# A change to a kernel

A Trainium2 kernel in raw Bass. Each change is traced through the code before it is run; then its result is given, and at the end why.

## The inputs

From the reference program:

~~~python
D_MODEL = 1024
BATCH = 1
SEQ = 512
DEPTH = 2
GRID_W = 64
CTX_LEN = 256
N_MIXERS = 2
GLA_HEADS = 4
GLA_DK = D_MODEL // 2
GLA_DV = D_MODEL
GLA_HEAD_K = GLA_DK // GLA_HEADS
GLA_HEAD_V = GLA_DV // GLA_HEADS
GLA_GATE_RANK = 16
GLA_TAU = 16.0
GLA_CHUNK = 64
LRU_WIDTH = D_MODEL
LRU_BLOCKS = 4
LRU_BLOCK = LRU_WIDTH // LRU_BLOCKS
LRU_C = 8.0
CONV_W = 4
CONV_LEFT = 2
FFN_HIDDEN = -(-8 * D_MODEL // (3 * 256)) * 256
EPS = 1e-6
kernel_name = "hybrid_gla_rglru_prefix_dit"
_drawn_inputs = setup_inputs
def setup_inputs(seed: int = 0) -> dict:
    key = jax.random.key(seed)
    ks = list(jax.random.split(key, 32))
    n_gla = (DEPTH + 1) // 2
    n_lru = DEPTH // 2
    D = D_MODEL
    nrm = lambda k, shape, s: jax.random.normal(k, shape, jnp.float32) * s
    u_a = jax.random.uniform(ks[21], (n_lru, 2, LRU_WIDTH), jnp.float32, 0.9, 0.999)
    s_root = u_a ** (1.0 / LRU_C)
    return {
        'x': nrm(ks[0], (BATCH, SEQ, D), 1.0),
        'c': nrm(ks[1], (BATCH, D), 1.0),
        'ctx': nrm(ks[2], (BATCH, CTX_LEN, D), 1.0),
        'c_ctx': nrm(ks[3], (D,), 1.0),
        'norm_mix_g': 1.0 + nrm(ks[4], (DEPTH, D), 0.1),
        'norm_ffn_g': 1.0 + nrm(ks[5], (DEPTH, D), 0.1),
        'w_mod': nrm(ks[6], (DEPTH, D, 6 * D), D ** -0.5),
        'b_mod': nrm(ks[7], (DEPTH, 6 * D), 0.02),
        'gla_w_in': nrm(ks[8], (n_gla, D, 2 * GLA_DK + 2 * GLA_DV), D ** -0.5),
        'gla_gate_w1': nrm(ks[9], (n_gla, 2, D, GLA_GATE_RANK), D ** -0.5),
        'gla_gate_w2': nrm(ks[10], (n_gla, 2, GLA_GATE_RANK, GLA_DK), GLA_GATE_RANK ** -0.5),
        'gla_gate_b': nrm(ks[11], (n_gla, 2, GLA_DK), 0.5),
        'gla_head_norm_g': 1.0 + nrm(ks[12], (n_gla, GLA_HEAD_V), 0.1),
        'gla_w_out': nrm(ks[13], (n_gla, GLA_DV, D), GLA_DV ** -0.5),
        'lru_w_in': nrm(ks[14], (n_lru, D, 2 * LRU_WIDTH), D ** -0.5),
        'lru_conv_w': nrm(ks[15], (n_lru, CONV_W, LRU_WIDTH), CONV_W ** -0.5),
        'lru_conv_b': nrm(ks[16], (n_lru, LRU_WIDTH), 0.02),
        'lru_gate_a_w': nrm(ks[17], (n_lru, 2, LRU_BLOCKS, LRU_BLOCK, LRU_BLOCK), LRU_BLOCK ** -0.5),
        'lru_gate_a_b': nrm(ks[18], (n_lru, 2, LRU_WIDTH), 0.1),
        'lru_gate_x_w': nrm(ks[19], (n_lru, 2, LRU_BLOCKS, LRU_BLOCK, LRU_BLOCK), LRU_BLOCK ** -0.5),
        'lru_gate_x_b': nrm(ks[20], (n_lru, 2, LRU_WIDTH), 0.1),
        'lru_lambda': jnp.log(s_root) - jnp.log1p(-s_root),
        'lru_w_out': nrm(ks[22], (n_lru, LRU_WIDTH, D), LRU_WIDTH ** -0.5),
        'ffn_w1': nrm(ks[23], (DEPTH, D, FFN_HIDDEN), D ** -0.5),
        'ffn_w3': nrm(ks[24], (DEPTH, D, FFN_HIDDEN), D ** -0.5),
        'ffn_w2': nrm(ks[25], (DEPTH, FFN_HIDDEN, D), FFN_HIDDEN ** -0.5),
        'final_norm_g': 1.0 + nrm(ks[26], (D,), 0.1),
    }
def setup_inputs(seed=0):
    import zlib
    import numpy as np
    out = dict(_drawn_inputs(seed))
    spreads = {}
    factors = {'lru_gate_a_b': 4.921}
    for name, (base, spread) in spreads.items():
        noise = np.random.default_rng([zlib.crc32(name.encode()), seed]).standard_normal(out[name].shape)
        drawn = base * np.exp(spread * noise) if base else spread * noise
        out[name] = __import__('jax').numpy.asarray(drawn.astype(out[name].dtype))
    for name, factor in factors.items():
        out[name] = (out[name] * factor).astype(out[name].dtype)
    return out
~~~

## The kernel

This version passes the check below. Parts that the changes do not touch are left out, as marked.

~~~python
from contextlib import ExitStack
import concourse.bass as bass
from concourse import mybir
P = 128
F32 = mybir.dt.float32
F32R = mybir.dt.float32r
BF16 = mybir.dt.bfloat16
I32 = mybir.dt.int32
ALU = mybir.AluOpType
ACT = mybir.ActivationFunctionType
LAT, CTX = 512, 256
TOK = LAT + CTX
D = 1024
KT = D // P
HEADS = 4
CHUNK = 64
NCH = TOK // CHUNK
TT = TOK // P
# ... lines 19 to 22 left out
ROWS = LAT // GRID_W
FFN = 2816
FT = FFN // P
FFN_PARTS = [(0, 8), (8, 8), (16, 6)]
# ... lines 27 to 29 left out
BOTH = [(0, 0, LAT), (1, LAT, CTX)]
ONLY_LAT = [(0, 0, LAT)]
BLOCKS = 4
def duo_table():
    begun = [("turn", i) for i in range(4)] + [("stat", 0), "tlow"]
    ended = list(begun)
    def add(*names):
# ... lines 37 to 46 stand in the diff
        begun += [("g", h)] + [("u", h, g) for g in range(4)]
        ended += [("u", h, 0), ("u", h, 1), ("u", h, 2), ("g", h), ("u", h, 3)]
    add(("o", HEADS - 1))
    begun += [("out", 0, 0), ("ot", HEADS - 1)]
    ended += [("ot", HEADS - 1), ("out", 0, 0)]
    add(*[("out", 0, n) for n in range(1, 4)])
    def ffn(layer):
        for part, (first, n) in enumerate(FFN_PARTS):
# ... lines 55 to 60 left out
    for n in range(BLOCKS):
        add(("ly", n))
        if n < BLOCKS - 1:
            add(("lu", n + 1))
        add(*[("lg", n, g) for g in range(4)])
    add(*[("out", 1, n) for n in range(4)], ("stat", 3))
    ffn(1)
    add(*[("fin", t) for t in range(4)])
# ... lines 69 to 75 stand in the diff
    assert len(begun) == len(ended) == len(table)
    return table
def chunk_table():
    names = ["gate1"]
    for h in range(HEADS):
        names += [("qk", h), ("v", h), ("g", h)]
# ... lines 82 to 84 left out
        for part, (first, n) in enumerate(FFN_PARTS):
# ... lines 86 to 97 left out
SEC_FIRST = [1, 0]
SEC_HEAD = 2
V_BMOD, V_NMIX, V_NFFN = 0, 96, 112
V_C, V_GB, V_HN, V_CW, V_CB, V_BA, V_BX, V_LAM, V_END = 0, 16, 24, 26, 58, 66, 82, 98, 114
class Steps:
    def __init__(self, eng, sem):
        self.eng, self.sem, self.k = eng, sem, 0
    def mark(self, ins):
        ins.then_inc(self.sem, 1)
        self.k += 1
# ... lines 108 to 112 left out
def build(nc, x, c, ctx_in, c_ctx, norm_mix_g, norm_ffn_g, w_mod, b_mod, gla_w_in, gla_gate_w1, gla_gate_w2,
# ... lines 114 to 116 left out
    with es:
# ... lines 118 to 123 left out
        def place(name, shape, dt, offset):
            return nc.alloc_sbuf_tensor_at(name, shape, dt, offset=offset)
        KB = 1024
        X_AT, A_AT, H_AT = region(24 * KB), region(48 * KB), region(48 * KB)
        W_AT, M_AT, T_AT = region(48 * KB), region(8 * KB), region(24 * KB)
# ... lines 129 to 133 left out
        xres = place("xres", [P, KT, TOK], F32, X_AT)
        a_hi = place("a_hi", [P, KT, TOK], F32R, A_AT)
        a_lo = place("a_lo", [P, KT, TOK], F32R, A_AT + 24 * KB)
        h_hi = place("h_hi", [P, 8, TOK], F32R, H_AT)
        h_lo = place("h_lo", [P, 8, TOK], F32R, H_AT + 24 * KB)
        raw = [place(f"raw{b}", [P, 8, 256], F32, W_AT + 8 * KB * b) for b in range(2)]
        w_hi = [place(f"w_hi{b}", [P, 8, 256], F32R, W_AT + 8 * KB * (2 + b)) for b in range(2)]
# ... lines 141 to 150 stand in the diff
        normed = [place(f"normed{b}", [P, TOK], F32, T_AT + 18 * KB + 3 * KB * b) for b in range(2)]
        o_all = place("o_all", [P, 8, TOK], F32, H_AT)
        t_low = place("t_low", [64, TOK], F32, H_AT + 18 * KB)
        gate2 = place("gate2", [64, 2, P], F32, H_AT + 22 * KB)
        states = place("states", [P, 22, 256], F32, H_AT + 24 * KB)
        k_end = place("k_end", [P, 2, TOK], F32, H_AT + (24 + 16) * KB)
# ... lines 157 to 164 left out
        gate = place("gate", [P, 2, TOK], F32, T_AT)
# ... lines 166 to 183 left out
        ident = small("ident", [P, P])
# ... lines 185 to 187 left out
        vec = small("vec", [P, 2, P])
        cs = small("cs", [P, KT, 32])
        pick = small("pick", [P, 2])
        mod = small("mod", [P, 2 * 6, KT, 2])
# ... lines 192 to 199 left out
        o_rms = small("o_rms", [P, 3, 8])
        duo_psum = [es.enter_context(nc.psum_tensor(f"duo{b}", [P, 3, 512], F32)) for b in range(2)]
        vec_psum = es.enter_context(nc.psum_tensor("vec_psum", [P, 512], F32))
        mod_psum = es.enter_context(nc.psum_tensor("mod_psum", [P, 512], F32))
# ... lines 204 to 211 stand in the diff
        mod_loaded = [sem(f"mod_loaded{b}") for b in range(2)]
        mod_used, mod_rowed, mod_turned, mod_ready = (sem("mod_used"), sem("mod_rowed"), sem("mod_turned"),
                                                      sem("mod_ready"))
        gate2_zeroed, gate2_loaded = sem("gate2_zeroed"), sem("gate2_loaded")
        duo_done = sem("duo_done")
        duo_moved = [sem(f"duo_moved{b}") for b in range(2)]
        act_step, dve_step = sem("act_step"), sem("dve_step")
        token_summed, rooted, diag_ready = sem("token_summed"), sem("rooted"), sem("diag_ready")
        squared, summed, scaled, hi_split, a_ready = (sem("squared"), sem("summed"), sem("scaled"),
                                                      sem("hi_split"), sem("a_ready"))
        z_logged, cum_ready, exps_ready = sem("z_logged"), sem("cum_ready"), sem("exps_ready")
        o_scale_ready, gated = sem("o_scale_ready"), sem("gated")
        hid_ready, att_ready = sem("hid_ready"), sem("att_ready")
        scans_added, fifth_state = sem("scans_added"), sem("fifth_state")
        early_hi, early_split = sem("early_hi"), sem("early_split")
        conv_done, u_ready, a_sq, factor, root, scanned, lruc_ready = (
            sem("conv_done"), sem("u_ready"), sem("a_sq"), sem("factor"), sem("root"), sem("scanned"),
            sem("lruc_ready"))
        u_rounded = sem("u_rounded")
        y_rooted, final_g_loaded, stored = sem("y_rooted"), sem("final_g_loaded"), sem("stored")
        l_exp, l_w = sem("l_exp"), sem("l_w")
        DUO, CH = duo_table(), chunk_table()
        def duo(name):
            return duo_psum[DUO[name][0]]
# ... lines 236 to 240 left out
        def wait_done(eng, name):
            eng.wait_ge(duo_done, DUO[name][2] + 1)
        def wait_moved(eng, name):
            eng.wait_ge(duo_moved[DUO[name][0]], DUO[name][1] + 1)
        def moved(ins, name):
            ins.then_inc(duo_moved[DUO[name][0]], 1)
        def sec_buffer(s, h):
            return sec_rows[1 if s > 6 or (s, h) == (6, 1) else 0]
        TURNED = slice(256, 272)
# ... lines 250 to 252 left out
        def _(sp):
            def load(name, first, second):
                ch = CH[name]
                if ch >= 2:
                    sp.wait_ge(lo_ready, 4 * (ch - 1))
                for dst, src in (first, second):
                    sp.dma_start(dst, src).then_inc(raw_loaded[ch % 2], 16)
            def columns(name, w, col, rows=8):
                r = raw[CH[name] % 2]
                v = w.rearrange("(k p) n -> p k n", p=P)
                m = rows // 2
                load(name, (r[:, 0:m], v[:, 0:m, bass.ds(col, 256)]), (r[:, m:rows], v[:, m:rows, bass.ds(col, 256)]))
            def mod_pieces(s, *pieces):
                v = w_mod[s // 6].rearrange("(k p) n -> p k n", p=P)
                for p in pieces:
# ... lines 268 to 297 stand in the diff
            qk = gla_w_in[0, :, 0:2 * LAT].rearrange("(k p) (s n) -> p k s n", p=P, s=2)
            def qk_load(h):
                r = raw[CH[("qk", h)] % 2]
                load(("qk", h), (r[:, :, 0:P], qk[:, :, 0, bass.ds(h * P, P)]),
                     (r[:, :, P:2 * P], qk[:, :, 1, bass.ds(h * P, P)]))
            def v_load(h):
                columns(("v", h), gla_w_in[0], 2 * LAT + 256 * h)
            def g_load(h):
                columns(("g", h), gla_w_in[0], 2 * LAT + D + 256 * h)
            def gate2_load(h):
                for d in range(2):
# ... lines 309 to 317 stand in the diff
                if h < HEADS - 1:
                    wait_done(sp, ("gate", h))
                    gate2_load(h + 1)
# ... lines 321 to 327 stand in the diff
                    columns(("out", 0, 1), gla_w_out[0], 256)
                mod_pieces(s, 2, 3)
                if h < HEADS - 1:
                    g_load(h + 1)
                mod_pieces(s, 4, 5, 6, 7)
# ... lines 333 to 410 left out
        def _(pe):
            def duo_wait(name):
                slot, use, _ = DUO[name]
                if use:
                    pe.wait_ge(duo_moved[slot], use)
            def done(ins):
                ins.then_inc(duo_done, 1)
            def chunk_wait(name):
                pe.wait_ge(hi_ready, CH[name] + 1)
                pe.wait_ge(lo_ready, 4 * (CH[name] + 1))
            def tile_out(ps, t, part, n):
                return ps[:, t, 0:n] if part == 0 else ps[:, 2, t * CTX:t * CTX + n]
            def tile_row(chunk, name, parts, act_hi, act_lo, rows, k, t, k0=0, begin=None):
                ps, hi, lo = duo(name), w_hi[CH[chunk] % 2], w_lo[CH[chunk] % 2]
                last = k == rows - 1
                wh, wl = hi[:, k0 + k, t * P:(t + 1) * P], lo[:, k0 + k, t * P:(t + 1) * P]
                for part, s, n in parts:
                    opens = k == 0 and (begin is None or begin or part == 0)
                    pe.matmul(tile_out(ps, t, part, n), wh, act_hi[:, k, s:s + n], start=opens, stop=False,
                              skip_group_check=True)
                for part, s, n in parts:
                    pe.matmul(tile_out(ps, t, part, n), wh, act_lo[:, k, s:s + n], start=False, stop=False,
                              skip_group_check=True)
                for part, s, n in parts:
                    mm = pe.matmul(tile_out(ps, t, part, n), wl, act_hi[:, k, s:s + n], start=False, stop=last,
                                   skip_group_check=True)
                return mm
# ... lines 438 to 444 left out
            def tile_pair(chunk, name, parts, act_hi, act_lo, rows=8, ready=None, cols=(0, 1), k0=0):
                chunk_wait(chunk)
                duo_wait(name)
                if ready is not None and len(cols) == 2:
                    done(tile_rows(chunk, name, parts, act_hi, act_lo, range(rows), rows, ready))
                    return
                for t in cols:
                    for k in range(rows):
                        if ready is not None:
                            ready(k)
                        mm = tile_row(chunk, name, parts, act_hi, act_lo, rows, k, t, k0)
                done(mm)
            def a_wait(key):
                return lambda k: pe.wait_ge(a_ready, A_READY[key] + k + 1)
# ... lines 459 to 467 left out
            def mod_piece(s, p):
                if p in (0, 4):
                    pe.wait_ge(mod_rowed, 2 * s + p // 4)
                pe.wait_ge(mod_loaded[p % 2], 16 * (4 * (s - SEC_HEAD) + p // 2 + 1))
# ... lines 472 to 476 left out
                mm.then_inc(mod_used, 1)
            def mod_slot(*pieces):
                for s, p in pieces:
                    mod_piece(s, p)
            def turn(s, h):
                pe.wait_ge(mod_rowed, 2 * s + h + 1)
                if h == 0:
                    pe.wait_ge(mod_ready, s)
                for p in range(4):
                    c0 = TURNED.start + 8 * h + 2 * p
                    mm = pe.matmul(vec_psum[:, c0:c0 + 2], sec_buffer(s, h)[:, p * P:(p + 1) * P], pick[:], start=True,
                                   stop=True, skip_group_check=True)
                mm.then_inc(mod_turned, 1)
            def token_sums(n, parts):
                q = ("stat", n)
                pe.wait_ge(summed, SUMMED[n])
                duo_wait(q)
                for t in range((parts[-1][1] + parts[-1][2]) // P):
                    mm = pe.matmul(duo(q)[:, 1, 2 * t:2 * t + 2], sqsum[:, t * P:(t + 1) * P], ones[:, 0:2], start=True,
                                   stop=True, skip_group_check=True)
                mm.then_inc(token_summed, 1)
            def spread(n, parts):
                q = ("stat", n)
                pe.wait_ge(diag_ready, n + 1)
                for part, s, w in parts:
# ... lines 502 to 538 stand in the diff
                    for tau in range(TT):
                        dst = (duo(q)[:, t, tau * P:(tau + 1) * P] if tau < 4
# ... lines 541 to 548 stand in the diff
                pe.wait_ge(gate2_loaded, 32 * h + 32)
                duo_wait(q)
                for d in range(2):
                    for part, s, n in BOTH:
                        mm = pe.matmul(tile_out(duo(q), d, part, n), gate2[:, d], t_low[:, s:s + n], start=True,
                                       stop=True, skip_group_check=True)
                done(mm)
            def v_matmuls(h):
                chunk_wait(("v", h))
                q = ("v", h)
                duo_wait(q)
                hi, lo = w_hi[CH[q] % 2], w_lo[CH[q] % 2]
                for tau in range(TT):
                    dst = duo(q)[:, tau // 2, (tau % 2) * 256:(tau % 2) * 256 + 256]
                    for k in range(KT):
                        ah, al = a_hi[:, k, tau * P:(tau + 1) * P], a_lo[:, k, tau * P:(tau + 1) * P]
                        pe.matmul(dst, ah, hi[:, k], start=k == 0, stop=False, skip_group_check=True)
                        pe.matmul(dst, ah, lo[:, k], start=False, stop=False, skip_group_check=True)
                        mm = pe.matmul(dst, al, hi[:, k], start=False, stop=k == KT - 1, skip_group_check=True)
                done(mm)
            def k_turns(h):
                q = ("kt", h)
                wait_moved(pe, ("qk", h))
                duo_wait(q)
# ... lines 573 to 598 left out
            def o_matmuls(h):
# ... lines 600 to 602 left out
                duo_wait(q)
# ... lines 604 to 606 left out
                for tau in range(TT):
                    for d in range(2):
                        for c in range(2):
                            n = 2 * tau + c
                            s = STATE_BEFORE[d][n]
                            if s is not None:
                                mm = pe.matmul(flat(q)[CHUNK * c:CHUNK * (c + 1), tau * 256:(tau + 1) * 256],
# ... lines 614 to 616 left out
            def o_turns(h):
                q = ("ot", h)
                wait_moved(pe, ("o", h))
                duo_wait(q)
                for v in range(2):
                    for tau in range(TT):
                        mm = pe.transpose(flat(q)[:, v * TOK + tau * P:v * TOK + (tau + 1) * P],
                                          o_tok[:, tau, v * P:(v + 1) * P], ident[:])
                done(mm)
            for h in range(HEADS):
                s = SEC_HEAD + h
                gate_matmuls(h)
# ... lines 629 to 639 stand in the diff
                mod_slot((s, 2), (s, 3))
                att_matmuls(h)
                chunk_wait(("g", h))
                duo_wait(("g", h))
                for g in range(4):
                    mm = tile_rows(("g", h), ("g", h), BOTH, a_hi, a_lo, (2 * g, 2 * g + 1))
                    if g == 3:
                        done(mm)
                    if g == 0:
                        wait_moved(pe, ("v", h))
                        wait_moved(pe, ("kt", h))
# ... lines 651 to 655 left out
            def project_out(layer, parts):
                for n in range(4):
                    name = ("out", layer, n)
                    if layer == 0 and n == 0:
                        chunk_wait(name)
                        duo_wait(name)
                        ready = split_wait(0)
# ... lines 663 to 665 left out
                    else:
                        tile_pair(name, name, parts, a_hi, a_lo,
                                  ready=split_wait(layer) if n == 0 else None)
# ... lines 669 to 716 left out
        def _(act):
            steps = Steps(act, act_step)
            def high(name, q_before=None, cols=256, rows=8):
                ch = CH[name]
                b = ch % 2
                act.wait_ge(raw_loaded[b], 32 * (ch // 2 + 1))
                if q_before is not None:
                    wait_done(act, q_before)
                act.activation(w_hi[b][:, 0:rows, 0:cols], raw[b][:, 0:rows, 0:cols], ACT.Copy).then_inc(hi_ready, 1)
            def part_psum(q, part):
                ps = duo(q)
                return ps[:, 0:2, :] if part == 0 else ps[:, 2, :].rearrange("p (t n) -> p t n", t=2)
            def tile_psum(q, t, part):
                ps = duo(q)
# ... lines 731 to 736 left out
            def prep(layer, which, parts):
                n = 2 * layer + which
                q = ("stat", n)
                act.wait_ge(token_summed, n + 1)
                tiles = (parts[-1][1] + parts[-1][2]) // P
                act.activation(rms[:, 0, 0:tiles], duo(q)[:, 1, 0:2 * tiles:2],
# ... lines 743 to 751 stand in the diff
                        if part == 0 and (layer, which) == (1, 0):
                            dst = dst.rearrange("p (c r) -> p r c", r=ROWS)
                            src = src.rearrange("p (r c) -> p r c", r=ROWS)
                        ins = act.activation(dst, src, ACT.Identity, bias=mod[:, sec, m, part:part + 1])
                    ins.then_inc(hi_split, 1)
            def row_copy(s, h):
# ... lines 758 to 792 stand in the diff
                for tau in range(TT):
                    steps.mark(act.activation(o_tok[:, tau], flat(("o", h))[:, tau * 256:(tau + 1) * 256], ACT.Square,
                                              accum_out=o_rms[:, 0, tau:tau + 1]))
                steps.wait()
                steps.link(act.activation(o_rms[:, 1, 0:TT], o_rms[:, 0, 0:TT], ACT.Ln, bias=eps[:, 0:1],
                                          scale=1.0 / 256))
                act.activation(o_rms[:, 2, 0:TT], o_rms[:, 1, 0:TT], ACT.Exp, scale=-0.5).then_inc(o_scale_ready, 1)
# ... lines 800 to 975 left out
        def _(dve):
            steps = Steps(dve, dve_step)
            def part_psum(q, part):
                ps = duo(q)
                return ps[:, 0:2, :] if part == 0 else ps[:, 2, :].rearrange("p (t n) -> p t n", t=2)
# ... lines 981 to 983 left out
            def section(s, row):
                dve.wait_ge(mod_turned, 2 * s + 2)
                ps, c0 = (mod_psum, 0) if s in (0, 1) else (vec_psum, TURNED.start)
                dve.tensor_tensor(mod[:, row], ps[:, c0:c0 + 16].rearrange("p (m v) -> p m v", v=2),
                                  vec[:, 0, V_BMOD + 8 * row:V_BMOD + 8 * row + 8].unsqueeze(2).broadcast_to([P, 8, 2]),
                                  ALU.add).then_inc(mod_ready, 1)
            def add_squares(pair, width):
                dve.wait_ge(squared, pair + 1)
                for t in range(2):
                    ins = dve.tensor_tensor(sqsum[:, 0:width], sqsum[:, 0:width], sq[pair % 2][:, t, 0:width], ALU.add)
                    if t == 0:
                        steps.link(ins)
                ins.then_inc(summed, 1)
                dve.wait_ge(summed, pair + 1)
            def clear_sum():
                steps.link(dve.memset(sqsum[:], 0.0))
            def prep(layer, which, parts):
# ... lines 1001 to 1003 left out
                sec = 6 * layer + 3 * which
                dve.wait_ge(mod_ready, [1, 6, 8, 11][n])
# ... lines 1006 to 1011 left out
                if n == 0:
                    dve.wait_ge(consts_made, 1)
                dve.tensor_tensor(rdiag[:, 0:tiles], ident[:].unsqueeze(1).broadcast_to([P, tiles, P]),
# ... lines 1015 to 1023 stand in the diff
                    for part, s, w in parts:
                        ins = dve.scalar_tensor_tensor(out=normed[m % 2][:, s:s + w], in0=xres[:, m, s:s + w],
                                                       scalar=gain[:, n, m, part:part + 1],
                                                       in1=tile_psum(("stat", n), 0, part),
                                                       op0=ALU.mult, op1=ALU.mult)
# ... lines 1029 to 1034 stand in the diff
                        scale(m + 1)
                    else:
                        dve.wait_ge(scaled, 8 * n + 8)
                        moved(dve.memset(zero[:], 0.0), ("stat", n))
                    dve.wait_ge(hi_split, HI_SPLIT[n] + m + 1)
                    for part, s, w in parts:
                        dst, hi, src = a_lo[:, m, s:s + w], a_hi[:, m, s:s + w], normed[m % 2][:, s:s + w]
                        if part == 0 and (layer, which) == (1, 0):
                            dst = dst.rearrange("p (c r) -> p r c", r=ROWS)
                            hi = hi.rearrange("p (c r) -> p r c", r=ROWS)
                            src = src.rearrange("p (r c) -> p r c", r=ROWS)
# ... lines 1046 to 1051 stand in the diff
            dve.wait_ge(vec_ready, 1)
            steps.wait()
            lam = vec[:, 1, V_LAM:V_LAM + 16]
            steps.link(dve.tensor_scalar(lw[:, 1], lam, -1.0, 0.0, ALU.mult, ALU.max))
            steps.link(dve.tensor_scalar(lw[:, 2], lam, 0.0, None, ALU.max))
            dve.tensor_tensor(lw[:, 3], lw[:, 1], lw[:, 2], ALU.add).then_inc(l_w, 1)
            dve.wait_ge(consts_made, 1)
# ... lines 1059 to 1074 stand in the diff
            steps.link(dve.reciprocal(lw[:, 2], lw[:, 2]))
            steps.link(dve.tensor_tensor(lw[:, 0], lw[:, 0], lw[:, 2], ALU.mult))
            steps.link(dve.tensor_tensor(lw[:, 2], lw[:, 0], lw[:, 0], ALU.mult))
            steps.link(dve.tensor_scalar(lw[:, 3], lw[:, 2], 1.0 / 15, 1.0 / 13, ALU.mult, ALU.add))
# ... lines 1079 to 1086 left out
            dve.wait_ge(consts_made, 1)
# ... lines 1088 to 1092 left out
            def o_columns(h):
# ... lines 1094 to 1096 left out
                for t in range(2):
                    o = o_all[:, 2 * h + t]
                    ins = dve.scalar_tensor_tensor(out=o, in0=flat(q)[:, t * TOK:(t + 1) * TOK],
# ... lines 1100 to 1106 left out
            for h in range(HEADS):
# ... lines 1108 to 1113 left out
                for d, last in ((0, CHUNK - 1), (1, 0)):
                    b4 = bcum[:, d].rearrange("p (n c) -> p n c", c=CHUNK)
                    ins = dve.tensor_tensor(zg[:, d].rearrange("p (n c) -> p n c", c=CHUNK),
# ... lines 1117 to 1129 left out
                for n_, buf in enumerate((k_end, k_inv)):
                    for part, c0, n in BOTH:
                        kp = tile_psum(q, 1, part).unsqueeze(1).broadcast_to([P, 2, n])
                        ins = dve.tensor_tensor(buf[:, :, c0:c0 + n], kp, buf[:, :, c0:c0 + n], ALU.mult)
# ... lines 1134 to 1152 left out
                for g, (d, chunks) in enumerate(STATE_GROUPS):
                    qu = ("u", h, g)
                    wait_done(dve, qu)
                    for i, n in enumerate(chunks):
# ... lines 1157 to 1160 left out
                        else:
                            ins = dve.scalar_tensor_tensor(out=states[:, new], in0=states[:, STATE_BEFORE[d][n]],
# ... lines 1163 to 1184 left out
            def residual_loop(of, layer, place_, parts, pair=None, permuted=False):
# ... lines 1186 to 1188 left out
                for n in range(4):
                    q = of + (n,)
                    wait_done(dve, q)
                    for t in range(2):
                        for part, s, w in parts:
# ... lines 1194 to 1199 left out
                            ins = dve.scalar_tensor_tensor(out=xt, in0=src,
# ... lines 1201 to 1350 left out
~~~

## The check

Each version is built for the chip and then run in the instruction-level simulator with its race detector on. The run must end, and the outputs must be finite and agree with the reference within bounds. A version can fail by a data race, a semaphore race, a deadlock, NaN or inf, wrong values, a read of memory that it has not written, or a refusal by the build. The simulator fills memory that was never written with NaN and refuses most reads of bytes that still belong to an earlier tile.

## Change 1, to the kernel above

~~~diff
--- before.py
+++ after.py
@@ -37,10 +37,11 @@
         begun.extend(names)
         ended.extend(names)
     for h in range(HEADS):
-        add(("gate", h))
         if h:
-            add(("o", h - 1))
-        add(("qk", h), ("v", h), ("kt", h))
+            add(("gate", h), ("o", h - 1), ("qk", h))
+        else:
+            add(("qk", h), ("gate", h))
+        add(("v", h), ("kt", h))
         if h:
             add(("ot", h - 1))
         add(("att", h))
@@ -69,7 +70,7 @@
     slots, used, table = {}, [0, 0], {}
     last = 1
     for name in begun:
-        last = slots[name] = 1 - (last if name[0] != "u" else slots[("g", name[1])])
+        last = slots[name] = last if name in ("tlow", ("v", 0)) else 1 - (last if name[0] != "u" else slots[("g", name[1])])
     for name in begun:
         table[name] = (slots[name], used[slots[name]], ended.index(name))
         used[slots[name]] += 1
@@ -141,10 +142,11 @@
         w_lo = [place(f"w_lo{b}", [P, 8, 256], F32R, W_AT + 8 * KB * (4 + b)) for b in range(2)]
         mod_ring = [place(f"mod_ring{b}", [P, 8, P], F32, M_AT + 4 * KB * b) for b in range(2)]
         sec_rows = [place("sec_rows0", [P, 512], F32, H_AT + 46 * KB), place("sec_rows1", [P, 512], F32, T_AT + 22 * KB)]
-        first_rows = place("first_rows", [P, D], F32, W_AT + 40 * KB)
-        mod_first = [place("mod_first0", [P, 8, D], F32, H_AT), place("mod_first1", [P, 8, D], F32, A_AT)]
+        first_rows = place("first_rows", [P, D], F32, A_AT + 44 * KB)
+        mod_first = place("mod_first", [P, 8, D], F32, H_AT)
+        mod_second = [place("mod_second0", [P, 8, 512], F32, A_AT), place("mod_second1", [P, 8, 512], F32, H_AT + 32 * KB)]
         vec_rows = place("vec_rows", [P, 2, P], F32, A_AT + 32 * KB)
-        x_rows = place("x_rows", [P, TT, D], F32, T_AT)
+        x_rows = place("x_rows", [P, TT, D], F32, W_AT + 16 * KB)
         sq = [place(f"sq{b}", [P, 2, TOK], F32, T_AT + 6 * KB * b) for b in range(2)]
         sqsum = place("sqsum", [P, TOK], F32, T_AT + 12 * KB)
         rdiag = place("rdiag", [P, TT, P], F32, T_AT + 15 * KB)
@@ -204,8 +206,10 @@
         def sem(name):
             return es.enter_context(nc.semaphore(name))
         consts_made, pads_made, pick_made = sem("consts_made"), sem("pads_made"), sem("pick_made")
-        vec_loaded, x_loaded = sem("vec_loaded"), sem("x_loaded")
-        first_loaded = [[sem(f"first_loaded{b}_{k}") for k in range(4)] for b in range(2)]
+        vec_loaded, x_loaded = sem("vec_loaded"), [sem(f"x_loaded{b}") for b in range(2)]
+        first_loaded = [sem(f"first_loaded{k}") for k in range(4)]
+        second_loaded = [[sem(f"second_loaded{n}_{k}") for k in range(2)] for n in range(2)]
+        second_used, half_ready = sem("second_used"), sem("half_ready")
         vec_turned, vec_ready, cs_ready = sem("vec_turned"), sem("vec_ready"), sem("cs_ready")
         raw_loaded = [sem(f"raw_loaded{b}") for b in range(2)]
         hi_ready, lo_ready = sem("hi_ready"), sem("lo_ready")
@@ -268,30 +272,22 @@
                     sp.wait_ge(mod_used, 8 * (s - SEC_HEAD) + p + 1)
                     sp.dma_start(mod_ring[p % 2][:], v[:, :, bass.ds((s % 6) * D + p * P, P)]).then_inc(
                         mod_loaded[p % 2], 16)
-            def rows(dst, src):
-                sp.dma_start(dst, src).then_inc(vec_loaded, 16)
-            r0, r1 = vec_rows[:, 0], vec_rows[:, 1]
-            rows(r0[V_BMOD:V_BMOD + 96], b_mod.rearrange("l (m p) -> (l m) p", p=P))
-            rows(r0[V_NMIX:V_NMIX + 16], norm_mix_g.rearrange("l (m p) -> (l m) p", p=P))
-            rows(r0[V_NFFN:V_NFFN + 16], norm_ffn_g.rearrange("l (m p) -> (l m) p", p=P))
-            rows(r1[V_C:V_C + 8], c.rearrange("b (m p) -> (b m) p", p=P))
-            rows(r1[V_C + 8:V_C + 16], c_ctx.rearrange("(m p) -> m p", p=P))
-            rows(r1[V_GB:V_GB + 8], gla_gate_b.rearrange("j d (m p) -> (j d m) p", p=P))
-            rows(r1[V_HN:V_HN + 2], gla_head_norm_g.rearrange("j (m p) -> (j m) p", p=P))
-            rows(r1[V_CW:V_CW + 32], lru_conv_w.rearrange("j w (m p) -> (j w m) p", p=P))
-            rows(r1[V_CB:V_CB + 8], lru_conv_b.rearrange("j (m p) -> (j m) p", p=P))
-            rows(r1[V_BA:V_BA + 16], lru_gate_a_b.rearrange("j d (m p) -> (j d m) p", p=P))
-            rows(r1[V_BX:V_BX + 16], lru_gate_x_b.rearrange("j d (m p) -> (j d m) p", p=P))
-            rows(r1[V_LAM:V_LAM + 16], lru_lambda.rearrange("j d (m p) -> (j d m) p", p=P))
-            def first_section(b):
-                sec = SEC_FIRST[b]
-                for k in range(0, KT, 2):
-                    sp.dma_start(mod_first[b][:, k:k + 2], w_mod[0].rearrange("(k p) n -> p k n", p=P)[
-                        :, k:k + 2, sec * D:(sec + 1) * D]).then_inc(first_loaded[b][k // 2], 16)
-            first_section(0)
-            sp.dma_start(x_rows[:, 0:4], x[0].rearrange("(t p) n -> p t n", p=P)).then_inc(x_loaded, 16)
-            sp.dma_start(x_rows[:, 4:6], ctx_in[0].rearrange("(t p) n -> p t n", p=P)).then_inc(x_loaded, 16)
-            first_section(1)
+            for n in range(2):
+                cols = slice(n * 512, (n + 1) * 512)
+                sp.dma_start(x_rows[:, 0:4, cols], x[0].rearrange("(t p) n -> p t n", p=P)[:, :, cols]
+                             ).then_inc(x_loaded[n], 16)
+                sp.dma_start(x_rows[:, 4:6, cols], ctx_in[0].rearrange("(t p) n -> p t n", p=P)[:, :, cols]
+                             ).then_inc(x_loaded[n], 16)
+            w_first = w_mod[0].rearrange("(k p) n -> p k n", p=P)
+            for k in range(0, KT, 2):
+                sp.dma_start(mod_first[:, k:k + 2], w_first[:, k:k + 2, SEC_FIRST[0] * D:(SEC_FIRST[0] + 1) * D]
+                             ).then_inc(first_loaded[k // 2], 16)
+            def second_half(n):
+                c0 = SEC_FIRST[1] * D + n * 512
+                for k in range(0, KT, 4):
+                    sp.dma_start(mod_second[n][:, k:k + 4], w_first[:, k:k + 4, c0:c0 + 512]
+                                 ).then_inc(second_loaded[n][k // 4], 16)
+            second_half(0)
             sp.wait_ge(pads_made, 1)
             g1 = gla_gate_w1[0].rearrange("d (k p) r -> d p k r", p=P)
             load("gate1", (raw[0][:, :, 0:RANK], g1[0]), (raw[0][:, :, 32:32 + RANK], g1[1]))
@@ -309,9 +305,11 @@
                     sp.dma_start(gate2[32 * d:32 * d + RANK, d], gla_gate_w2[0, d, :, bass.ds(h * P, P)]
                                  ).then_inc(gate2_loaded, 16)
             qk_load(0)
-            v_load(0)
+            second_half(1)
             sp.wait_ge(gate2_zeroed, 1)
             gate2_load(0)
+            v_load(0)
+            mod_pieces(SEC_HEAD, 0, 1)
             g_load(0)
             for h in range(HEADS):
                 s = SEC_HEAD + h
@@ -321,7 +319,8 @@
                     qk_load(h + 1)
                 else:
                     columns(("out", 0, 0), gla_w_out[0], 0)
-                mod_pieces(s, 0, 1)
+                if h:
+                    mod_pieces(s, 0, 1)
                 if h < HEADS - 1:
                     v_load(h + 1)
                 else:
@@ -502,37 +501,9 @@
                     mm = pe.matmul(tile_out(duo(q), 0, part, w), ones[:],
                                    rdiag[:, s // P:(s + w) // P].rearrange("p t n -> p (t n)"), start=True, stop=True)
                 done(mm)
-            pe.wait_ge(consts_made, 1)
-            pe.wait_ge(vec_loaded, 16 * 12)
-            pe.transpose(vec_psum[:, 0:P], vec_rows[:, 0], ident[:])
-            pe.transpose(vec_psum[:, P:P + V_END], vec_rows[0:V_END, 1], ident[0:V_END, 0:V_END]).then_inc(vec_turned, 1)
-            def first_section(b, between=None):
-                if b:
-                    pe.wait_ge(mod_ready, b)
-                for k in range(KT):
-                    if between is not None and k == KT - 2:
-                        between()
-                    if k % 2 == 0:
-                        pe.wait_ge(first_loaded[b][k // 2], 16)
-                    g = 32 * (k % 4)
-                    for n, ps in enumerate((mod_psum, vec_psum)):
-                        mm = pe.matmul(ps[g:g + 32, :], cs[:, k], mod_first[b][:, k, n * 512:(n + 1) * 512], start=k < 4,
-                                       stop=k >= 4, tile_position=(0, g), skip_group_check=True)
-                mm.then_inc(mod_used, 1)
-                if b:
-                    spread(0, BOTH)
-                pe.wait_ge(mod_rowed, 2 * b + 2)
-                pe.wait_ge(pick_made, 1)
-                for p in range(8):
-                    mm = pe.matmul(mod_psum[:, 2 * p:2 * p + 2], first_rows[:, p * P:(p + 1) * P], pick[:],
-                                   start=True, stop=True, skip_group_check=True)
-                    if p % 4 == 3:
-                        mm.then_inc(mod_turned, 1)
-            pe.wait_ge(cs_ready, 1)
-            first_section(0)
-            pe.wait_ge(x_loaded, 32)
-            for i in range(4):
+            def x_turn(i):
                 q = ("turn", i)
+                pe.wait_ge(x_loaded[i // 2], 32)
                 duo_wait(q)
                 for t in range(2):
                     f = 2 * i + t
@@ -541,8 +512,69 @@
                                else duo(q)[:, 2, t * CTX + (tau - 4) * P:t * CTX + (tau - 3) * P])
                         mm = pe.transpose(dst, x_rows[:, tau, f * P:(f + 1) * P], ident[:])
                 mm.then_inc(duo_done, 1)
-            first_section(1, lambda: token_sums(0, BOTH))
-            tile_pair("gate1", "tlow", BOTH, a_hi, a_lo, ready=a_wait(("prep", 0, 0)), cols=(0,))
+            def first_turn(b, n):
+                pe.wait_ge(mod_rowed, 2 * b + n + 1)
+                pe.wait_ge(pick_made, 1)
+                for p in range(4 * n, 4 * n + 4):
+                    mm = pe.matmul(mod_psum[:, 2 * p:2 * p + 2], first_rows[:, p * P:(p + 1) * P], pick[:],
+                                   start=True, stop=True, skip_group_check=True)
+                mm.then_inc(mod_turned, 1)
+            def second_products(n):
+                for k in range(KT):
+                    if k % 4 == 0:
+                        pe.wait_ge(second_loaded[n][k // 4], 16)
+                    g = 32 * (k % 4)
+                    mm = pe.matmul((mod_psum, vec_psum)[n][g:g + 32, :], cs[:, k], mod_second[n][:, k], start=k < 4,
+                                   stop=k >= 4, tile_position=(0, g), skip_group_check=True)
+                mm.then_inc((second_used, mod_used)[n], 1)
+            pe.wait_ge(consts_made, 1)
+            x_turn(0)
+            x_turn(1)
+            pe.wait_ge(vec_loaded, 16 * 12)
+            pe.transpose(vec_psum[:, 0:P], vec_rows[:, 0], ident[:])
+            pe.transpose(vec_psum[:, P:P + V_END], vec_rows[0:V_END, 1], ident[0:V_END, 0:V_END]).then_inc(vec_turned, 1)
+            x_turn(2)
+            x_turn(3)
+            pe.wait_ge(cs_ready, 1)
+            for k in range(KT):
+                if k % 2 == 0:
+                    pe.wait_ge(first_loaded[k // 2], 16)
+                g = 32 * (k % 4)
+                for n, ps in enumerate((mod_psum, vec_psum)):
+                    mm = pe.matmul(ps[g:g + 32, :], cs[:, k], mod_first[:, k, n * 512:(n + 1) * 512], start=k < 4,
+                                   stop=k >= 4, tile_position=(0, g), skip_group_check=True)
+            mm.then_inc(mod_used, 1)
+            first_turn(0, 0)
+            first_turn(0, 1)
+            token_sums(0, BOTH)
+            pe.wait_ge(mod_ready, 1)
+            second_products(0)
+            spread(0, BOTH)
+            first_turn(1, 0)
+            second_products(1)
+            chunk_wait("gate1")
+            chunk_wait(("qk", 0))
+            duo_wait(("qk", 0))
+            hi, lo = w_hi[CH["gate1"] % 2], w_lo[CH["gate1"] % 2]
+            def low_rank(k, part):
+                out = duo("tlow")[:, 1, :] if part == 0 else vec_psum[:, 0:CTX]
+                _, s, n = BOTH[part]
+                pe.matmul(out, hi[:, k, 0:P], a_hi[:, k, s:s + n], start=k == 0, stop=False, skip_group_check=True)
+                pe.matmul(out, hi[:, k, 0:P], a_lo[:, k, s:s + n], start=False, stop=False, skip_group_check=True)
+                return pe.matmul(out, lo[:, k, 0:P], a_hi[:, k, s:s + n], start=False, stop=k == KT - 1,
+                                 skip_group_check=True)
+            for k in range(KT):
+                a_wait(("prep", 0, 0))(k)
+                low_rank(k, 0)
+                for j in ((), (), (0, 1, 2), (3,), (4,), (5,), (6,), (7,))[k]:
+                    mm = low_rank(j, 1)
+                if k == KT - 1:
+                    done(mm)
+                for t in range(2):
+                    mm = tile_row(("qk", 0), ("qk", 0), BOTH, a_hi, a_lo, 8, k, t, begin=t == 0)
+                if k == 1:
+                    first_turn(1, 1)
+            done(mm)
             wait_moved(pe, "tlow")
             def gate_matmuls(h):
                 q = ("gate", h)
@@ -629,11 +661,14 @@
                 if h:
                     o_matmuls(h - 1)
                     mod_slot((s - 1, 6), (s - 1, 7))
-                tile_pair(("qk", h), ("qk", h), BOTH, a_hi, a_lo)
                 if h:
+                    tile_pair(("qk", h), ("qk", h), BOTH, a_hi, a_lo)
                     turn(s - 1, 1)
-                v_matmuls(h)
-                mod_slot((s, 0), (s, 1))
+                    v_matmuls(h)
+                    mod_slot((s, 0), (s, 1))
+                else:
+                    mod_slot((s, 0), (s, 1))
+                    v_matmuls(h)
                 k_turns(h)
                 if h:
                     o_turns(h - 1)
@@ -743,9 +778,15 @@
                                ACT.Sqrt, bias=eps[:, 0:1], scale=1.0 / D).then_inc(rooted, 1)
                 sec = 6 * layer + 3 * which
                 if n == 0:
-                    first_copy(1)
-                    act.wait_ge(mod_ready, 2)
+                    first_copy(1, 0)
+                    high("gate1", None, P)
+                    high(("qk", 0))
+                    act.wait_ge(half_ready, 1)
                 for m in range(KT):
+                    if n == 0 and m == 2:
+                        first_copy(1, 1)
+                    if n == 0 and m == 4:
+                        act.wait_ge(mod_ready, 2)
                     act.wait_ge(scaled, 8 * n + m + 1)
                     for part, s, w in parts:
                         dst, src = a_hi[:, m, s:s + w], normed[m % 2][:, s:s + w]
@@ -758,35 +799,53 @@
                 act.wait_ge(mod_used, 8 * s + 4 * h - 10)
                 act.wait_ge(mod_turned, 2 * s + h)
                 act.activation(sec_buffer(s, h)[:], mod_psum[:], ACT.Copy).then_inc(mod_rowed, 1)
-            act.wait_ge(vec_ready, 1)
-            act.wait_ge(consts_made, 1)
-            act.activation(cs[:, :, 0:2].rearrange("p k v -> p v k"), vec[:, 1, V_C:V_C + 16].rearrange("p (v k) -> p v k", v=2),
-                           ACT.Silu).then_inc(cs_ready, 1)
-            def first_copy(b):
-                act.wait_ge(mod_used, b + 1)
+            def rows(dst, src):
+                act.dma_start(dst, src).then_inc(vec_loaded, 16)
+            r0, r1 = vec_rows[:, 0], vec_rows[:, 1]
+            rows(r0[V_BMOD:V_BMOD + 96], b_mod.rearrange("l (m p) -> (l m) p", p=P))
+            rows(r0[V_NMIX:V_NMIX + 16], norm_mix_g.rearrange("l (m p) -> (l m) p", p=P))
+            rows(r0[V_NFFN:V_NFFN + 16], norm_ffn_g.rearrange("l (m p) -> (l m) p", p=P))
+            rows(r1[V_C:V_C + 8], c.rearrange("b (m p) -> (b m) p", p=P))
+            rows(r1[V_C + 8:V_C + 16], c_ctx.rearrange("(m p) -> m p", p=P))
+            rows(r1[V_GB:V_GB + 8], gla_gate_b.rearrange("j d (m p) -> (j d m) p", p=P))
+            rows(r1[V_HN:V_HN + 2], gla_head_norm_g.rearrange("j (m p) -> (j m) p", p=P))
+            rows(r1[V_CW:V_CW + 32], lru_conv_w.rearrange("j w (m p) -> (j w m) p", p=P))
+            rows(r1[V_CB:V_CB + 8], lru_conv_b.rearrange("j (m p) -> (j m) p", p=P))
+            rows(r1[V_BA:V_BA + 16], lru_gate_a_b.rearrange("j d (m p) -> (j d m) p", p=P))
+            rows(r1[V_BX:V_BX + 16], lru_gate_x_b.rearrange("j d (m p) -> (j d m) p", p=P))
+            rows(r1[V_LAM:V_LAM + 16], lru_lambda.rearrange("j d (m p) -> (j d m) p", p=P))
+            def first_copy(b, n):
                 if b:
-                    act.wait_ge(mod_turned, 2 * b)
-                for n, ps in enumerate((mod_psum, vec_psum)):
-                    act.activation(first_rows[:, n * 512:(n + 1) * 512], ps[:], ACT.Copy).then_inc(mod_rowed, 1)
-            first_copy(0)
-            for i in (1, 3):
+                    act.wait_ge((second_used, mod_used)[n], 2 * n + 1 - n)
+                    act.wait_ge(mod_turned, 2)
+                else:
+                    act.wait_ge(mod_used, 1)
+                act.activation(first_rows[:, n * 512:(n + 1) * 512], (mod_psum, vec_psum)[n][:], ACT.Copy
+                               ).then_inc(mod_rowed, 1)
+            def x_copy(i):
                 q = ("turn", i)
                 wait_done(act, q)
                 steps.mark(act.activation(xres[:, 2 * i:2 * i + 2, 0:LAT], part_psum(q, 0), ACT.Copy))
                 moved(act.activation(xres[:, 2 * i:2 * i + 2, LAT:TOK], part_psum(q, 1), ACT.Copy), q)
-            for i in range(4):
-                wait_moved(act, ("turn", i))
+            x_copy(1)
+            act.wait_ge(vec_ready, 1)
+            act.activation(cs[:, :, 0:2].rearrange("p k v -> p v k"), vec[:, 1, V_C:V_C + 16].rearrange("p (v k) -> p v k", v=2),
+                           ACT.Silu).then_inc(cs_ready, 1)
+            act.preload_act_table_set("sqrt_and_others")
             for n in range(4):
+                if n == 2:
+                    x_copy(3)
+                wait_moved(act, ("turn", n))
                 square(n, n, TOK)
-            high("gate1", None, P)
+            first_copy(0, 0)
+            first_copy(0, 1)
             prep(0, 0, BOTH)
-            high(("qk", 0))
             act.preload_act_table_set("natural_log_exp_and_others")
             act.wait_ge(l_w, 1)
             act.activation(lw[:, 0], lw[:, 3], ACT.Exp, scale=-1.0).then_inc(l_exp, 1)
             wait_done(act, "tlow")
-            steps.mark(act.activation(t_low[:, 0:LAT], duo("tlow")[0:64, 0, :], ACT.Copy))
-            moved(act.activation(t_low[:, LAT:TOK], duo("tlow")[0:64, 2, 0:CTX], ACT.Copy), "tlow")
+            steps.mark(act.activation(t_low[:, 0:LAT], duo("tlow")[0:64, 1, :], ACT.Copy))
+            moved(act.activation(t_low[:, LAT:TOK], vec_psum[0:64, 0:CTX], ACT.Copy), "tlow")
             high(("v", 0), "tlow")
             def o_scales(h):
                 wait_done(act, ("o", h))
@@ -1015,9 +1074,17 @@
                                   rms[:, 1, 0:tiles].unsqueeze(2).broadcast_to([P, tiles, P]), ALU.mult
                                   ).then_inc(diag_ready, 1)
                 wait_done(dve, ("stat", n))
+                def second_section(n):
+                    dve.wait_ge(mod_turned, 3 + n)
+                    row = SEC_FIRST[1]
+                    c0 = V_BMOD + 8 * row + 4 * n
+                    dve.tensor_tensor(mod[:, row, 4 * n:4 * n + 4],
+                                      mod_psum[:, 8 * n:8 * n + 8].rearrange("p (m v) -> p m v", v=2),
+                                      vec[:, 0, c0:c0 + 4].unsqueeze(2).broadcast_to([P, 4, 2]),
+                                      ALU.add).then_inc((half_ready, mod_ready)[n], 1)
                 if n == 0:
-                    section(1, SEC_FIRST[1])
-                    dve.wait_ge(mod_ready, 2)
+                    second_section(0)
+                    dve.wait_ge(half_ready, 1)
                 def scale(m):
                     if m >= 2:
                         dve.wait_ge(hi_split, HI_SPLIT[n] + m - 1)
@@ -1029,6 +1096,9 @@
                     ins.then_inc(scaled, 1)
                 scale(0)
                 for m in range(KT):
+                    if n == 0 and m == 3:
+                        second_section(1)
+                        dve.wait_ge(mod_ready, 2)
                     if m + 1 < KT:
                         if m >= 1:
                             dve.wait_ge(a_ready, A_READY[("prep", layer, which)] + m)
@@ -1046,6 +1116,13 @@
                         ins = dve.scalar_tensor_tensor(out=dst, in0=src, scalar=mod[:, sec, m, part:part + 1],
                                                        in1=hi.bitcast(F32), op0=ALU.add, op1=ALU.subtract)
                     ins.then_inc(a_ready, 1)
+            def x_copy(i):
+                q = ("turn", i)
+                wait_done(dve, q)
+                steps.mark(dve.tensor_copy(xres[:, 2 * i:2 * i + 2, 0:LAT], part_psum(q, 0)))
+                moved(dve.tensor_copy(xres[:, 2 * i:2 * i + 2, LAT:TOK], part_psum(q, 1)), q)
+            clear_sum()
+            x_copy(0)
             dve.wait_ge(vec_turned, 1)
             steps.mark(dve.tensor_copy(vec[:, 0], vec_psum[:, 0:P]))
             dve.tensor_copy(vec[:, 1, 0:V_END], vec_psum[:, P:P + V_END]).then_inc(vec_ready, 1)
@@ -1059,16 +1136,11 @@
             steps.link(dve.tensor_tensor(pick[:], ident[:, 0:2], ident[:, 32:34], ALU.add))
             steps.link(dve.tensor_tensor(pick[:], pick[:], ident[:, 64:66], ALU.add))
             dve.tensor_tensor(pick[:], pick[:], ident[:, 96:98], ALU.add).then_inc(pick_made, 1)
+            x_copy(2)
+            for n in range(4):
+                add_squares(n, TOK)
             section(0, SEC_FIRST[0])
             dve.memset(gate2[:], 0.0).then_inc(gate2_zeroed, 1)
-            for i in (0, 2):
-                q = ("turn", i)
-                wait_done(dve, q)
-                steps.mark(dve.tensor_copy(xres[:, 2 * i:2 * i + 2, 0:LAT], part_psum(q, 0)))
-                moved(dve.tensor_copy(xres[:, 2 * i:2 * i + 2, LAT:TOK], part_psum(q, 1)), q)
-            clear_sum()
-            for n in range(4):
-                add_squares(n, TOK)
             prep(0, 0, BOTH)
             dve.wait_ge(l_exp, 1)
             steps.link(dve.tensor_scalar(lw[:, 2], lw[:, 0], 2.0, None, ALU.add))
~~~

### Trace

1. Hunks in order.
   - `duo_table`: `("qk",0)` now precedes `("gate",0)`; `tlow` and `("v",0)` keep the previous slot.
   - Places: `first_rows` to `A_AT+44K`, `mod_first` to `H_AT`, two 16 KiB `mod_second` buffers, `x_rows` to `W_AT+16K`.
   - Semaphores: `x_loaded` x2, `first_loaded` x4, `second_loaded` 2x2, `second_used`, `half_ready`.
   - SP: vector rows leave; x halves, first section, `second_half(0)`; later `second_half(1)`, `gate2_load(0)`, `v_load(0)`, `mod_pieces(2,0,1)`.
   - PE: x turns early, section 0, split section 1, a joint `tlow`/`qk0` loop; head 0 drops its `tile_pair` and reorders `mod_slot`.
   - ACT: vector-row DMAs, split `first_copy`, `high` calls moved into `prep`, `tlow` read from bank 1 and `vec_psum`.
   - DVE: `second_section` halves, earlier `clear_sum`, `x_copy` and `add_squares`.

2. Slots by hand, starting at `last = 1`: turn0..3 = 0,1,0,1; stat0 = 0; tlow = 0; qk0 = 1; gate0 = 0; v0 = 0; kt0 = 1; att0 = 0; g0 = 1. Slot 0 uses: turn0 0, turn2 1, stat0 2, tlow 3, gate0 4, v0 5. Slot 1: turn1 0, turn3 1, qk0 2, kt0 3. Before, tlow had slot 1 and the later slots were the same. Ended indices: turns 0-3, stat0 4, tlow 5, qk0 6, gate0 7, v0 8. PE calls `done` in that order: spread, `low_rank` at k = 7, `done(mm)` after the loop, `gate_matmuls(0)`, `v_matmuls(0)`. The counts agree.

3. Does tlow trample stat0, still live in slot 0? `spread` writes `[:,0]` and `[:,2,0:256]`; tlow writes `[:,1,:]` and `vec_psum[:,0:256]`. Bank 1 held the token sums, read by ACT's `Sqrt`, which raises `rooted`. PE's `spread` waits `diag_ready`, raised after DVE has scaled `rms[:,1]`, itself derived from that read. The DVE wait on `rooted` is in left-out lines, which the change does not touch. While DVE reads banks 0 and 2, PE writes bank 1. The Trainium skill's PSUM page makes collisions a matter of bank and quadrant, so these are apart.

4. Can tlow's `moved` pass stat0's on `duo_moved[0]`? DVE's stat0 memset at m = 7 precedes its eighth `a_ready`; PE waits `a_ready` 8 for the last tlow matmul; ACT waits that done before its `moved`. Counts 3 then 4 are ordered. `wait_moved(pe,"tlow")` needs 4, gate0's `duo_wait` 4, v0's 5.

5. `vec_psum` as tlow's second part: `second_products(1)` fills it, and `first_copy(1,1)` reads it and raises `mod_rowed` to 4. At k = 1 `first_turn(1,1)` waits 4. The first part-1 `low_rank` comes at k = 2, catching up j = 0,1,2; then one per k from 3 to 7. All eight j occur, j = 0 starts and j = 7 stops. ACT's t_low copy precedes `moved`, so later `turn` writes in that bank are ordered after.

6. `mod_psum`: `first_copy(0,0)` reads, `first_turn(0,0)` waits `mod_rowed` 1 and writes columns 0:8; `first_turn(0,1)` waits 2. `section(0,...)` waits `mod_turned` 2 and raises `mod_ready` to 1, which `second_products(0)` awaits. Then `first_copy(1,0)` gives `mod_rowed` 3, and `first_turn(1,0)` gives `mod_turned` 3. Does `first_turn(1,1)`, writing 8:16, collide with `second_section(0)` reading 0:8? PE has waited `a_ready` 2 by then, raised by DVE after that section, so the read is over. `mod_slot((2,0))` comes after `a_ready` 8, hence after `second_section(1)`.

7. Is there a cycle in the split prep? ACT: m = 0 and 1 after `half_ready`; at m = 2 `first_copy(1,1)` waits `mod_used` 2 (`2*1+1-1`) and `mod_turned` 2, both due from PE already. DVE: m = 0, 1, 2 yield `a_ready` 1, 2, 3; at m = 3 it waits `mod_turned` 4. PE reaches `first_turn(1,1)` needing only `a_ready` 2 and `mod_rowed` 4. ACT's m = 3 needs `scaled` 4, issued in DVE's m = 2; m = 4 needs `mod_ready` 2 from `second_section(1)`. No cycle. Before that loop PE waits `lo_ready` 8 for qk0. Its `high` now runs before `half_ready`, so the hi half is there. The engine making the lo halves is left out; if it sat on DVE after prep there would be a stop, but no printed DVE line makes it.

8. Start order: PE x_turn(2) needs `duo_moved[0]` 1 from DVE's first `x_copy`; x_turn(3) needs ACT's `x_copy(1)`, which precedes `vec_ready`. DVE's `x_copy(2)` comes after `pick`, then `add_squares`; ACT squares 0 and 1 need turn0 and turn1 only. Then `x_copy(3)` and square 2, which may wait on `summed`, already reachable. No circle.

9. Bytes. `x_rows` covers `W_AT` 16-40K, that is `w_hi0`, `w_hi1`, `w_lo0`; `high("gate1")` follows `second_used`, after all x turns. `first_rows` covers `A_AT` 44-48K, `a_lo` rows 6 and 7; these are written after DVE waits `mod_turned` 4, when the last read is over. `mod_second0` at `A_AT` 0-16K overlaps `a_hi` rows 0-5; ACT writes them after `half_ready`, past `second_products(0)`. `mod_second1` at `H_AT` 32-48K does not meet `mod_first` at 0-32K, and `k_end` and `sec_rows0` fill only later. `vec_rows` at 32-33K is clear of `mod_second0` and `first_rows`. `gate2` is zeroed after section 0, when `mod_first` is spent.

10. Removed waits: ACT dropped `consts_made`, but `vec_ready` follows DVE, follows `vec_turned`, follows PE's `consts_made` wait, so `cs` and `eps` are ordered. The twelve row DMAs still total `16*12`, and r0 0-128 and r1 0-114 are all covered. Each `x_loaded` gets two DMAs, 32; f = 2i+t lies in half i//2.

11. qk0 in the loop: `begin=t==0` opens bank 2 once at t = 0 and leaves t = 1 to overwrite cleared bits, as the skill's zero-region rule states. `duo_wait` asks `duo_moved[1]` 2. `w_hi0` is reused by v0 only after tlow's done. SP's `mod_pieces(2,0,1)` waits `mod_used` 1 and 2; `qk_load(1)` needs `lo_ready` 12, with nothing circular.

12. The riskiest new access is tlow in stat0's slot, closed by `diag_ready` and bank separation; next is `first_turn(1,1)` inside the loop, closed by `a_ready` 2. No fault found in the printed lines; a clean run is expected, with the left-out lo-half engine as the residual doubt.

Verdict before the run: it passes the check (chance of passing: 83 in 100).

### Result

The version passed the check. It also gave the right result on a Trainium2 chip.

## Why change 1 passed

A near version failed with a data race:

~~~text
PsumBankConflict: PSUM bank conflict (core 0): PE WRITE(duo0) and the earlier DVE READ(duo0) both use PSUM bank 2, partitions 0-31, and nothing orders them: the earlier instruction is DVE instruction #39 and engine PE is only synchronized with DVE instructions through #33.
[cut]
~~~

From that version to this one:

~~~diff
--- before.py
+++ after.py
@@ -557,11 +557,16 @@
             duo_wait(("qk", 0))
             hi, lo = w_hi[CH["gate1"] % 2], w_lo[CH["gate1"] % 2]
+            def low_rank(k, part):
+                out = duo("tlow")[:, 1, :] if part == 0 else vec_psum[:, 0:CTX]
+                _, s, n = BOTH[part]
+                pe.matmul(out, hi[:, k, 0:P], a_hi[:, k, s:s + n], start=k == 0, stop=False, skip_group_check=True)
+                pe.matmul(out, hi[:, k, 0:P], a_lo[:, k, s:s + n], start=False, stop=False, skip_group_check=True)
+                return pe.matmul(out, lo[:, k, 0:P], a_hi[:, k, s:s + n], start=False, stop=k == KT - 1,
+                                 skip_group_check=True)
             for k in range(KT):
                 a_wait(("prep", 0, 0))(k)
-                for w, a in ((hi, a_hi), (hi, a_lo), (lo, a_hi)):
-                    for part, s, n in BOTH:
-                        mm = pe.matmul(tile_out(duo("tlow"), 1, part, n), w[:, k, 0:P], a[:, k, s:s + n],
-                                       start=k == 0 and w is hi and a is a_hi, stop=k == KT - 1 and w is lo,
-                                       skip_group_check=True)
+                low_rank(k, 0)
+                for j in ((), (), (0, 1, 2), (3,), (4,), (5,), (6,), (7,))[k]:
+                    mm = low_rank(j, 1)
                 if k == KT - 1:
                     done(mm)
@@ -841,5 +846,5 @@
             wait_done(act, "tlow")
             steps.mark(act.activation(t_low[:, 0:LAT], duo("tlow")[0:64, 1, :], ACT.Copy))
-            moved(act.activation(t_low[:, LAT:TOK], duo("tlow")[0:64, 2, CTX:2 * CTX], ACT.Copy), "tlow")
+            moved(act.activation(t_low[:, LAT:TOK], vec_psum[0:64, 0:CTX], ACT.Copy), "tlow")
             high(("v", 0), "tlow")
             def o_scales(h):
~~~

The easiest place to break is `tlow`, which `duo_table` now keeps in the slot of `("stat", 0)`, slot 0, while the norm is still being applied. DVE's `scale(m)` reads `tile_psum(("stat", n), 0, part)`: bank 0 for the latents, columns 0 to 255 of bank 2 for the context. PE waits only for `a_ready` k + 1 before step k, so later `scale` reads are still to come when it writes.

The near version sent the context part through `tile_out(duo("tlow"), 1, part, n)`, columns 256 to 511 of that same bank 2. The columns are disjoint, but the Trainium skill's PSUM page makes a collision a matter of bank and quadrant. The message names the PE write, the DVE read and bank 2 of `duo0`; #39 is likely one of those context-part scale reads.

Here `out = duo("tlow")[:, 1, :] if part == 0 else vec_psum[:, 0:CTX]` leaves banks 0 and 2 to DVE. In `vec_psum`, `first_copy(1, 1)` must finish reading first: `first_turn(1, 1)` at k = 1 waits for `mod_rowed` 4, and `(0, 1, 2)` begins the context part at k = 2. In the kernel before the change `tlow` had slot 1, away from these reads.

The trace in hindsight. Step 3 decided it: `tlow` uses bank 1 and `vec_psum` while DVE reads banks 0 and 2. Step 5 closed the other half, with `mod_rowed` 4 ahead of the first context product at k = 2. Step 3 leaned on a left-out DVE wait on `rooted`, step 7 on the unseen maker of the lo halves, and step 8 on an unseen wait in `square`. The passing run settles these for the simulator, and the chip run gave the right result.

To carry over. When a result is moved into a PSUM slot that another engine is still reading, list the banks of every part of both, since disjoint columns of one bank still conflict; for a bank taken instead, find the wait that ends its last read.
